# A change to a kernel

A Trainium2 kernel in raw Bass. Each change is traced through the code before it is run; then its result is given, and at the end why.

## The inputs

From the reference program:

~~~python
D_MODEL = 1024
BATCH = 1
SEQ = 256
DEPTH = 2
DEC_BATCH = 8
DEC_SEQ = 1
PAST_LEN = 1024
PAGE_SIZE = 128
BRANCH_W = D_MODEL // 2
HEAD_DIM = 64
ROPE_THETA = 500000.0
EPS = 1e-6
NEG = -1e30
FORCE = 1e9
Q_BLOCK = 128
HG_HEADS = 4
HG_K = BRANCH_W // HG_HEADS
HG_V = BRANCH_W // HG_HEADS
HG_CHUNK = 64
DSA_HEADS = BRANCH_W // HEAD_DIM
DSA_KV_HEADS = 2
IDX_HEADS = 8
IDX_DIM = 64
DSA_TOPK = 256
NSA_HEADS = BRANCH_W // HEAD_DIM
NSA_KV_HEADS = 2
CMP_BLOCK = 32
CMP_STRIDE = 16
CMP_HIDDEN = HEAD_DIM
SEL_BLOCK = 64
SEL_TOPN = 16
WINDOW = 512
DSA_KV_W = DSA_KV_HEADS * HEAD_DIM
NSA_KV_W = NSA_KV_HEADS * HEAD_DIM
IN_SPLITS = (
    HG_HEADS * HG_K, HG_HEADS * HG_K, HG_HEADS * HG_V, BRANCH_W,
    DSA_HEADS * HEAD_DIM, DSA_KV_W, DSA_KV_W, IDX_HEADS * IDX_DIM, IDX_DIM, IDX_HEADS, BRANCH_W,
    NSA_HEADS * HEAD_DIM, NSA_KV_W, NSA_KV_W, NSA_KV_W, NSA_KV_W, NSA_KV_W, NSA_KV_W, NSA_HEADS * 3, BRANCH_W,
    D_MODEL, D_MODEL, D_MODEL,
)
def setup_inputs(seed: int = 0) -> dict:
    key = jax.random.key(seed)
    ks = jax.random.split(key, 20)
    nrm = lambda k, shape, scale: scale * jax.random.normal(k, shape, jnp.float32)
    n_pages = PAST_LEN // PAGE_SIZE
    n_used = DEC_BATCH * n_pages
    n_phys = n_used + (n_used + 3) // 4
    page_table = jax.random.permutation(ks[2], n_phys)[:n_used].reshape(DEC_BATCH, n_pages).astype(jnp.int32)
    wc = min(WINDOW, PAST_LEN)
    return {
        'x_prompt': nrm(ks[0], (BATCH, SEQ, D_MODEL), 1.0),
        'x_sample': nrm(ks[1], (DEC_BATCH, DEC_SEQ, D_MODEL), 1.0),
        'cache_kv': nrm(ks[3], (DEPTH, n_phys, PAGE_SIZE, CACHE_W), 1.0),
        'page_table': page_table,
        'state_win': nrm(ks[4], (DEPTH, DEC_BATCH, wc, WIN_W), 1.0),
        'state_hgrn': nrm(ks[5], (DEPTH, DEC_BATCH, HG_HEADS, HG_K, HG_V), 0.3),
        'norm_g': 1.0 + nrm(ks[6], (DEPTH, D_MODEL), 0.02),
        'w_in': nrm(ks[7], (DEPTH, D_MODEL, IN_COLS), D_MODEL ** -0.5),
        'hgrn_lb_logits': nrm(ks[8], (DEPTH, HG_HEADS * HG_K), 0.5),
        'hgrn_onorm_g': 1.0 + nrm(ks[9], (DEPTH, HG_HEADS * HG_V), 0.02),
        'dsa_qk_norm_g': 1.0 + nrm(ks[10], (DEPTH, 2, HEAD_DIM), 0.02),
        'dsa_idx_k_norm_g': 1.0 + nrm(ks[11], (DEPTH, IDX_DIM), 0.02),
        'nsa_qk_norm_g': 1.0 + nrm(ks[12], (DEPTH, 4, HEAD_DIM), 0.02),
        'nsa_cmp_pe': nrm(ks[13], (DEPTH, 2, CMP_BLOCK, HEAD_DIM), 0.1),
        'nsa_cmp_w1': nrm(ks[14], (DEPTH, 2, CMP_BLOCK * HEAD_DIM, CMP_HIDDEN), (CMP_BLOCK * HEAD_DIM) ** -0.5),
        'nsa_cmp_b1': nrm(ks[15], (DEPTH, 2, CMP_HIDDEN), 0.01),
        'nsa_cmp_w2': nrm(ks[16], (DEPTH, 2, CMP_HIDDEN, HEAD_DIM), CMP_HIDDEN ** -0.5),
        'w_branch': nrm(ks[17], (DEPTH, 3, BRANCH_W, D_MODEL), BRANCH_W ** -0.5),
        'w_out': nrm(ks[18], (DEPTH, D_MODEL, D_MODEL), D_MODEL ** -0.5),
    }
def setup_inputs(seed=0):
    import zlib
    import numpy as np
    out = dict(_drawn_inputs(seed))
    spreads = {}
    factors = {'hgrn_onorm_g': 5.776,
     'dsa_qk_norm_g': 7.088,
     'dsa_idx_k_norm_g': 6.094,
     'nsa_qk_norm_g': 4.405,
     'nsa_cmp_pe': 5.228,
     'nsa_cmp_b1': 43.758}
    for name, (base, spread) in spreads.items():
        noise = np.random.default_rng([zlib.crc32(name.encode()), seed]).standard_normal(out[name].shape)
        drawn = base * np.exp(spread * noise) if base else spread * noise
        out[name] = jnp.asarray(drawn.astype(out[name].dtype))
    for name, factor in factors.items():
        out[name] = (out[name] * factor).astype(out[name].dtype)
    return out
~~~

## The kernel

This version passes the check below. Parts that the changes do not touch are left out, as marked.

~~~python
import numpy as np
import concourse.bass as bass
from concourse import mybir
from contextlib import ExitStack
F32 = mybir.dt.float32
I32 = mybir.dt.int32
ALU = mybir.AluOpType
ACT = mybir.ActivationFunctionType
AXX = mybir.AxisListType.X
D = 1024
LP = 256
NS = 8
LT = LP + NS
DEPTH = 2
PAST = 1024
PAGE = 128
NPG = PAST // PAGE
BW = D // 2
HD = 64
# ... lines 20 to 32 left out
GB = 4
# ... lines 34 to 43 left out
SLABS = [
    _pair("iq0", C_IQ, Z_IQ, 0), _pair("iq1", C_IQ, Z_IQ, 1),
    ("ikw", [(C_IK, HD), (C_IK, HD + NH)], [("T", Z_IK, 0, 128), ("T", Z_IW, 128, NH)]),
    ("dkv", [(C_DK, 256)], [("T", Z_DK, 0, 128), ("V", "rows", 128, 128, 128)]),
    ("n1", [(C_NCK, 256)], [("T", Z_NCK, 0, 128), ("T", Z_NCV, 128, 128)]),
    ("n2", [(C_NSK, 256)], [("T", Z_NSK, 0, 128), ("V", "rows", 128, 128, 704)]),
    ("n3", [(C_NWK, 256)], [("T", Z_NWK, 0, 128), ("V", "win", 128, 128, 128)]),
    ("n4", [(C_NBG, 24)], [("T", Z_NBG, 0, 24)]),
    _pair("dq0", C_DQ, Z_DQ, 0), _pair("dq1", C_DQ, Z_DQ, 1),
    _pair("nq0", C_NQ, Z_NQ, 0), _pair("nq1", C_NQ, Z_NQ, 1),
    ("hf0", [(C_HF, 256)], [("T", Z_HF, 0, 128), ("T", Z_HF + 1, 128, 128)]),
    ("hf1", [(C_HF + 256, 256)], [("T", Z_HF + 2, 0, 128), ("T", Z_HF + 3, 128, 128)]),
    ("hq0", [(C_HQ, 256)], [("T", Z_HQ, 0, 128), ("T", Z_HQ + 1, 128, 128)]),
    ("hq1", [(C_HQ + 256, 256)], [("T", Z_HQ + 2, 0, 128), ("T", Z_HQ + 3, 128, 128)]),
    ("hi0", [(C_HI, 256)], [("V", "hv", 0, 256, 0)]),
    ("hi1", [(C_HI + 256, 256)], [("V", "hv", 0, 256, 256)]),
# ... lines 60 to 87 left out
for _i, _n in enumerate(STREAM):
# ... lines 89 to 93 left out
for _n in FRONT + BACK + GATES:
    if _n in SLAB_OF:
        for _j, _job in enumerate(SLAB_OF[_n][2]):
            JOB_AT[_n, _j] = NJOB
            NJOB += 2 if _job[0] == "V" else 1
# ... lines 99 to 164 left out
def hybrid_step(nc, x_prompt, x_sample, cache_kv, page_table, state_win, state_hgrn, norm_g, w_in,
# ... lines 166 to 169 left out
    with ctx:
        def sb(name, shape, dt=F32):
            return ctx.enter_context(nc.sbuf_tensor(name, shape, dt))
        def sem(name):
            return ctx.enter_context(nc.semaphore(name))
# ... lines 175 to 200 left out
        lbl = sb("lbl", [128, DEPTH + 1, 4])
        lb = sb("lb", [128, 4])
        lb1 = sb("lb1", [128, 4])
        pt = sb("pt", [1, NS * NPG], I32)
# ... lines 205 to 209 left out
        arena = sb("arena", [128, ARENA])
        def at(off, *shape, rows=128):
            n = int(np.prod(shape))
            assert off + n <= ARENA, (off, shape)
            v = arena[0:rows, off:off + n]
            if len(shape) == 2:
                v = v.rearrange("p (a b) -> p a b", a=shape[0])
            if len(shape) == 3:
                v = v.rearrange("p (a b c) -> p a b c", a=shape[0], b=shape[1])
            if len(shape) == 4:
                v = v.rearrange("p (a b c d) -> p a b c d", a=shape[0], b=shape[1], c=shape[2])
# ... lines 221 to 232 left out
        ikst = at(14112, 2, NPG, HD)
        ikT = at(15136, 2, PAST, rows=HD)
        RD = at(17184, 2, 64)
        idxT = at(17312, NPG, NS)
# ... lines 237 to 242 left out
        S = at(14112, NS, 4, 128)
# ... lines 244 to 262 left out
        V = at(0, NS, NPG, 2, 128)
        cT = at(8192, 2, GB, PAST)
        Vw = at(16384, NS, 4, 128)
        kst = at(18432, 4, 512)
# ... lines 267 to 274 left out
        SS = [SSx[:, 1032 * a:1032 * a + n] for a, n in enumerate((PAST + 1, PAST + 1, WIN + 1))]
        hid = at(24824, 2, GB, NCS)
# ... lines 277 to 295 left out
        class Steps:
# ... lines 297 to 302 left out
            def before(self, r, step):
                assert self.lead
                return r * self.n + (self.steps.index(step) + 1)
            def mark(self, step):
                assert self.steps[self.done % len(self.steps)] == step, (step, self.steps, self.done)
                self.done += 1
# ... lines 309 to 322 stand in the diff
        norm_a = Steps("norm_a", ["rstd"])
# ... lines 324 to 336 left out
        skey_p = Steps("skey_p", ["T 0", "T 1", "dot 0", "dot 1"], lead=1)
        skey_a = Steps("skey_a", ["T 0", "T 1", "relu 0", "relu 1"])
# ... lines 339 to 347 left out
        at_a = Steps("at_a", ["e 0"] + sum([[f"e {u + 1}"] * (u < 5) + [f"pt {u}"] for u in U], []))
# ... lines 349 to 354 left out
        pg_p = Steps("pg_p", sum([[f"T {i}"] + [f"s {i - 1}"] * (i > 0) for i in range(NPG)], []) + ["s 7", "T win", "s win"], lead=1)
        pg_a = Steps("pg_a", [f"T {i}" for i in range(0, NPG, 2)] + ["T win"])
        pg_v = Steps("pg_v", ["q"] + [f"T {i}" for i in range(1, NPG, 2)], lead=1)
        dc_p = Steps("dc_p", sum([[f"h {g} 0", f"h {g} 1", f"ck {g}", f"cv {g}"] for g in range(2)], [])
# ... lines 359 to 380 left out
        def pair_half(v, g, src):
            return (v.rearrange("p k (j g c) -> p k j g c", j=2, g=2)[:, :, :, g, :],
                    src.rearrange("p k (j c) -> p k j c", j=2))
        def slab_sources(name, l):
            v = slab_view(name)
            wl = w_in[bass.ds(l, 1), :, :].rearrange("a (p k) c -> p (a k) c", k=KD)
            if name in SLAB_OF:
                out, o = [], 0
                for g, (col, width) in enumerate(SLAB_OF[name][1]):
                    src = wl[:, :, col:col + width]
                    if name[:2] in PAIRS:
                        out.append(pair_half(v, g, src))
                    else:
                        out.append((v[:, :, o:o + width], src))
# ... lines 395 to 400 left out
            if name[0] == "b":
                wb = w_branch[bass.ds(l, 1), a, :, 512 * i:512 * i + 512]
                if a == 0:
                    return [(v[:, :, :], wb.rearrange("a (j p) d -> p (a j) d", j=4))]
                w = wb.rearrange("a (g j p) d -> g p (a j) d", g=2, j=4)
# ... lines 406 to 420 stand in the diff
            sp.dma_start(xp[:, :, :], x_prompt[0].rearrange("(t p) d -> p t d", t=2)).then_inc(x_in, 16)
            sp.dma_start(xs[:, :], x_sample.rearrange("s o d -> s (o d)")).then_inc(x_in, 16)
            for i in range(DEPTH):
                sp.dma_start(lbl[:, i, :], hgrn_lb_logits[i].rearrange("(h k) -> k h", h=4)).then_inc(x_in, 16)
# ... lines 425 to 431 stand in the diff
                    at_ = STREAM.index(name)
                    if at_ >= NSLOT:
                        old = STREAM[at_ - NSLOT]
                        if old in SLAB_OF:
# ... lines 436 to 442 stand in the diff
                sp.dma_start(gx[:, :], norm_g[l1, :].rearrange("a (p k) -> p (a k)", k=KD)).then_inc(small_in, 16)
                sp.dma_start(gho[:, :], hgrn_onorm_g[l1, :].rearrange("a (h v) -> v (a h)", h=4)).then_inc(small_in, 16)
                sp.dma_start(gains_row[0:2, :], dsa_qk_norm_g[l1].rearrange("a g d -> (a g) d")).then_inc(small_in, 16)
                sp.dma_start(gains_row[2:3, :], dsa_idx_k_norm_g[l1]).then_inc(small_in, 16)
                sp.dma_start(gains_row[3:7, :], nsa_qk_norm_g[l1].rearrange("a g d -> (a g) d")).then_inc(small_in, 16)
                sp.dma_start(pe_row[:, :, :], nsa_cmp_pe[l1].rearrange("a k s d -> s (a k) d")).then_inc(small_in, 16)
                for h in halves:
                    sp.dma_start(b1[h, :], nsa_cmp_b1[l1].rearrange("a k d -> d (a k)")).then_inc(small_in, 16)
                    sp.dma_start(w2[h, :, h], nsa_cmp_w2[l1].rearrange("a k c d -> c (a k) d")).then_inc(small_in, 16)
# ... lines 452 to 468 stand in the diff
                sp.wait_ge(sidx_v.sem, sidx_v(l, "new"))
                for h in range(4):
                    sp.dma_start(S[:, :, h, :], state_hgrn[l1, :, h].rearrange("a s k v -> k (a s) v")).then_inc(S_in, 16)
                for name in GATES + STREAM[len(SLABS):len(SLABS) + 1]:
                    send(name)
                for kv, w in enumerate((w1, w1v)):
                    if kv:
                        sp.wait_ge(w1v_zero, l + 1)
                    for h in halves:
                        sp.dma_start(w[h, :, h], nsa_cmp_w1[l1, kv].rearrange("a (s d) c -> d (a s) c", d=HD)).then_inc(w1_in[kv], 16)
                sp.wait_ge(hg_p.sem, hg_p(l, "od"))
# ... lines 480 to 501 stand in the diff
        @block.gpsimd
        def _(pool):
            nc.gpsimd.memset(w1[:, :, :], 0.0)
            nc.gpsimd.memset(w2[:, :, :], 0.0)
            nc.gpsimd.memset(QF[:, :, :], 0.0)
# ... lines 507 to 516 stand in the diff
                pool.dma_start(one(s_rows[l1, :, 0, :]), row[0:NS, 2, :]).then_inc(rows_out, 16)
                pool.dma_start(one(s_win[l1, :, WIN - 1, :]), wrow[0:NS, 2, :]).then_inc(rows_out, 16)
# ... lines 519 to 530 stand in the diff
                for kv, z in enumerate((Z_NCK, Z_NCV)):
                    for i in range(2):
                        nc.gpsimd.tensor_copy(XW[:, kv, i, 0:NCP, :], Z[:, z, i * CS:i * CS + NCP * CS].rearrange("p (n c) -> p n c", c=CS))
                        nc.gpsimd.tensor_copy(XW[:, kv, i, NCP, :], peT[:, kv, i * CS:(i + 1) * CS])
# ... lines 535 to 549 stand in the diff
            pool.wait_ge(x_ready, DEPTH + 1)
# ... lines 551 to 553 left out
        def is_T(job):
            return job[0] != "V"
        @block.tensor
        def _(pe):
            mm = nc.tensor.matmul
            pe.wait_ge(consts_in, 16)
# ... lines 560 to 569 stand in the diff
                last.then_inc(norm_p.sem, norm_p.mark("small"))
# ... lines 571 to 579 left out
                def project(name, only=None):
# ... lines 581 to 584 left out
                    for j, job in enumerate(jobs):
# ... lines 586 to 605 left out
                for name in FRONT:
# ... lines 607 to 621 left out
                    for i in range(n):
# ... lines 623 to 629 stand in the diff
                    for z, r, o, b in ((Z_DK, 128, 0, 0), (Z_IK, HD, 128, 0), (Z_NCK, 128, 192, 0), (Z_NCV, 128, 320, 0),
                                       (Z_NSK, 128, 0, 1), (Z_NWK, 128, 128, 1)):
# ... lines 632 to 638 stand in the diff
                for h in range(NH):
# ... lines 640 to 645 left out
                pe.wait_ge(sidx_v.sem, sidx_v(l, "iwd"))
# ... lines 647 to 663 stand in the diff
                    for u in range(2):
                        pe.wait_ge(skey_a.sem, skey_a(r, f"T {u}"))
                        pe.wait_ge(skey_v.sem, skey_v.before(r, f"sum {u}"))
                        for i in range(NPG):
                            cols = bass.ds((s2 * 2 + u) * NH, NH)
                            last = mm(ps[:, 6 + u, i * NH:i * NH + NH], ikT[:, u, i * 128:i * 128 + 128], QF[0:HD, 0, cols],
                                      start=True, stop=True)
                        last.then_inc(skey_p.sem, skey_p.mark(f"dot {u}"))
                pe.wait_ge(skey_v.sem, skey_v(l * (NS // 2) + (NS // 2 - 1), "sum 1"))
                for i in range(NPG):
# ... lines 674 to 751 left out
                for u in range(6):
                    if u < 5:
                        if u >= 1:
                            pe.wait_ge(at_a.sem, at_a(l, f"pt {u - 1}"))
# ... lines 756 to 766 left out
                    pe.wait_ge(at_a.sem, at_a(l, f"pt {u}"))
# ... lines 768 to 776 left out
                for kv in range(2):
                    pe.wait_ge(w1_in[kv], l * 32 + 32)
                    for i in range(CB):
                        last = mm(ps[0:16, kv, 0:128], XW[:, kv, i // CS, :, i % CS], w1s[kv][:, i, :], start=(i == 0), stop=(i == CB - 1))
# ... lines 781 to 787 stand in the diff
                    if kv == 0:
# ... lines 789 to 808 left out
                pe.wait_ge(gsel_in, l * 16 + 16)
# ... lines 810 to 816 left out
                    mm(ps[0:ROWS, i, :], K("zeros"), cst[:, 0:512], start=True, stop=False)
# ... lines 818 to 825 stand in the diff
                            if i == 0:
# ... lines 827 to 830 left out
                            last.then_inc(pg_p.sem, pg_p.mark(f"s {i}"))
                        def copied(i):
                            steps = pg_v if i % 2 else pg_a
                            return steps.sem, steps(r, f"T {i}")
                        for i in range(NPG):
                            pe.wait_ge(page_in[i % 4], (r * 2 + (i // 4 + 1)) * 32)
                            if i >= 2:
                                pe.wait_ge(*copied(i - 2))
                            for c in range(4):
                                last = nc.tensor.transpose(ps[:, 5 + i % 2, c * 128:c * 128 + 128], kst[:, i % 4, c * 128:c * 128 + 128], ident)
                            last.then_inc(pg_p.sem, pg_p.mark(f"T {i}"))
                            if i:
                                page_scores(i - 1)
                        page_scores(NPG - 1)
# ... lines 845 to 847 left out
                        last.then_inc(pg_p.sem, pg_p.mark("T win"))
                        pe.wait_ge(pg_a.sem, pg_a(r, "T win"))
                        mm(ps[0:ROWS, 4, :], QP[:, 1, :], KTw.rearrange("p t c -> p (t c)"), start=False, stop=False)\
                            .then_inc(pg_p.sem, pg_p.mark("s win"))
                    for kv in range(2):
                        for i in range(CB):
                            last = mm(ps[:, 7 - 2 * kv, 0:GB * NCS].rearrange("p (b n) -> p b n", b=GB), w1s[kv][:, i, :],
                                      cT[:, kv, :, i:i + CS * (NCS - 1) + 1:CS], start=(i == 0), stop=(i == CB - 1))
                        last.then_inc(dc_p.sem, dc_p.mark(f"h {g} {kv}"))
                    pe.wait_ge(dc_a.sem, dc_a(l, f"h {g} 0"))
                    mm(ps[:, 6, 0:GB * NCS], w2[:, 0, :], hid[:, 0], start=True, stop=True).then_inc(dc_p.sem, dc_p.mark(f"ck {g}"))
                    pe.wait_ge(dc_a.sem, dc_a(l, f"h {g} 1"))
                    for b in range(GB):
                        last = mm(ps[0:NCS, 7, b * 128:b * 128 + 128], hid[:, 1, b, :], w2[:, 1, :], start=True, stop=True)
                    last.then_inc(dc_p.sem, dc_p.mark(f"cv {g}"))
                for i in range(5):
                    last = mm(ps[0:ROWS, i, 0:64], K("zeros"), cst[:, 0:64], start=False, stop=True)
                last.then_inc(dc_p.sem, dc_p.mark("scores"))
                pe.wait_ge(dc_a.sem, dc_a(l, "cv 1"))
                for b in range(NS):
# ... lines 868 to 884 stand in the diff
                for a in range(3):
# ... lines 886 to 897 stand in the diff
                for a in range(3):
# ... lines 899 to 913 stand in the diff
                            mm(ps[0:ROWS, banks[a], 0:128], PTx[b % 2][:, a * NPG + i, :], V[:, b, i, a, :], start=False, stop=end and i == NPG - 1)
                    for i in range(4):
# ... lines 916 to 922 stand in the diff
                def arrived(name):
# ... lines 924 to 926 left out
                for a in range(3):
                    for i in range(4):
                        v = arrived(f"m{a}{i}")
# ... lines 930 to 939 left out
                    for i in range(2):
                        v = arrived(f"b{a}{i}")
# ... lines 942 to 949 left out
                for i in range(4):
                    v = arrived(f"o{i}")
# ... lines 952 to 962 left out
        def _(act):
# ... lines 964 to 966 left out
            act.wait_ge(lb_v, 1)
# ... lines 968 to 974 stand in the diff
                    A(squares[:, t, :], xp[:, t, :], ACT.Square, accum_out=sa[:, t:t + 1])
# ... lines 976 to 983 left out
                def evacuate(name, only=None):
                    for j, job in enumerate(SLAB_OF[name][2]):
# ... lines 986 to 989 left out
                        src = ps[0:min(job[3], 128), n % 2, 0:LT]
                        if name[:2] == "hf":
                            A(fT[:, job[1] - Z_HF, :], src, ACT.Sigmoid)
                            A(kT[:, job[1] - Z_HF, :], src, ACT.Sigmoid, scale=-1.0).then_inc(proj_free, 1)
                            continue
                        if job[0] == "Y":
                            A(Y[:, job[1] // 4, job[1] % 4, :], src, ACT.Silu).then_inc(proj_free, 1)
                            continue
                        if job[0] == "T":
                            A(Z[0:job[3], job[1], :], src, ACT.Silu if name[:2] == "hq" else ACT.Copy).then_inc(proj_free, 1)
# ... lines 1000 to 1038 left out
                act.wait_ge(sidx_p.sem, sidx_p(l, "iwb"))
# ... lines 1040 to 1046 stand in the diff
                        copy(ikT[:, u, :].rearrange("p (b c) -> p b c", b=2), ps[0:HD, 2 + 2 * u:4 + 2 * u, :]).then_inc(skey_a.sem, skey_a.mark(f"T {u}"))
                    for u in range(2):
                        act.wait_ge(skey_p.sem, skey_p(r, f"dot {u}"))
# ... lines 1050 to 1096 left out
                for u in range(6):
# ... lines 1098 to 1104 left out
                    copy(PT, ps[:, 3 * (u % 2):3 * (u % 2) + 3, :]).then_inc(at_a.sem, at_a.mark(f"pt {u}"))
# ... lines 1106 to 1120 left out
                act.wait_ge(cp_p.sem, cp_p(l, "t"))
# ... lines 1122 to 1128 stand in the diff
                            x = ps[:, 5, :].rearrange("p (c x) -> p c x", c=4)
                            copy(KT[:, 0], x[:, 0:4:3, :])
                            copy(cT[:, :, bass.ds(b, 1), i * 128:i * 128 + 128].rearrange("p k b c -> p k (b c)"), x[:, 1:3, :])\
                                .then_inc(pg_a.sem, pg_a.mark(f"T {i}"))
                        act.wait_ge(pg_p.sem, pg_p(r, "T win"))
                        copy(KTw, ps[:, 7, :].rearrange("p (t x) -> p t x", t=4)).then_inc(pg_a.sem, pg_a.mark("T win"))
                    for kv in range(2):
                        act.wait_ge(dc_p.sem, dc_p(l, f"h {g} {kv}"))
                        A(hid[:, kv].rearrange("p b n -> p (b n)"), ps[:, 7 - 2 * kv, 0:GB * NCS], ACT.Silu, bias=hbias[:, kv:kv + 1])\
                            .then_inc(dc_a.sem, dc_a.mark(f"h {g} {kv}"))
                    act.wait_ge(dc_p.sem, dc_p(l, f"ck {g}"))
                    copy(ckd[:, g * GB:(g + 1) * GB].rearrange("p b n -> p (b n)"), ps[:, 6, 0:GB * NCS]).then_inc(dc_a.sem, dc_a.mark(f"ck {g}"))
                    act.wait_ge(dc_p.sem, dc_p(l, f"cv {g}"))
                    copy(CV[0:NCS, g * GB:(g + 1) * GB].rearrange("p b n -> p (b n)"), ps[0:NCS, 7, :]).then_inc(dc_a.sem, dc_a.mark(f"cv {g}"))
                act.wait_ge(dc_p.sem, dc_p(l, "scores"))
# ... lines 1144 to 1150 left out
                act.wait_ge(dc_p.sem, dc_p(l, "t cmp"))
                copy(PTc[0:NCS, :], ps[0:NCS, 6, 0:ROWS]).then_inc(dc_a.sem, dc_a.mark("t cmp"))
                act.wait_ge(dc_v.sem, dc_v(l, "masked"))
                for a, n in enumerate((PAST + 1, PAST + 1, WIN + 1)):
                    A(SS[a][0:ROWS, 0:n], SS[a][0:ROWS, 0:n], ACT.Exp, bias=st[0:ROWS, 43 + a:44 + a], accum_out=sa[0:ROWS, 43 + a:44 + a])
                act.drain().then_inc(dc_a.sem, dc_a.mark("e"))
                act.wait_ge(dc_p.sem, dc_p(l, "PT"))
# ... lines 1158 to 1169 left out
        def _(ve):
# ... lines 1171 to 1175 left out
            ve.memset(lbl[:, DEPTH, :], 0.0)
# ... lines 1177 to 1182 left out
            RED(st[:, 0:4], lbl[:, 0:DEPTH, :].rearrange("p l h -> p h l"), AXX, ALU.max)
            ve.drain()
            TT(lbl[:, 0:DEPTH, :], lbl[:, 0:DEPTH, :], st[:, 0:4].unsqueeze(1).to_broadcast([128, DEPTH, 4]), ALU.subtract).then_inc(lb_v, 1)
            ve.wait_ge(lb_a, 1)
            RED(st[:, 0:4], lbl[:, 0:DEPTH, :].rearrange("p l h -> p h l"), AXX, ALU.add)
# ... lines 1188 to 1190 left out
            TT(lbl[:, 0:DEPTH, :], lbl[:, 0:DEPTH, :], st[:, 4:8].unsqueeze(1).to_broadcast([128, DEPTH, 4]), ALU.mult)
# ... lines 1192 to 1198 stand in the diff
                TS(T1[0:NS, 2, 0:NS], ident[0:NS, 0:NS], sa[0:NS, 2:3], None, ALU.mult).then_inc(norm_v.sem, norm_v.mark("diag"))
# ... lines 1200 to 1227 left out
                for g, h in enumerate(halves):
# ... lines 1229 to 1232 left out
                for i, z in enumerate((Z_DK, Z_NSK, Z_NWK)):
# ... lines 1234 to 1242 left out
                for h in range(NH):
                    ve.wait_ge(pidx_a.sem, pidx_a(l, f"relu {h}"))
                    for t, c in enumerate((slice(0, 128), slice(128, 384))):
# ... lines 1246 to 1260 left out
                TT(i2, i2, K("seq_rows", NS), ALU.mult)
# ... lines 1262 to 1268 stand in the diff
                        ve.wait_ge(skey_a.sem, skey_a(r, f"relu {u}"))
                        rd = RD[:, u, :].rearrange("p (i h) -> p i h", i=NPG)
                        TT(rd, rd, iwB[:, bass.ds(s * NH, NH)].unsqueeze(1).to_broadcast([128, NPG, NH]), ALU.mult)
                        ve.drain()
                        RED(idxT[:, :, bass.ds(s, 1)], rd, AXX, ALU.add).then_inc(skey_v.sem, skey_v.mark(f"sum {u}"))
# ... lines 1274 to 1295 left out
                def decays(i):
# ... lines 1297 to 1307 left out
                    else:
                        b = cb.rearrange("p h (c t) -> p h c t", c=4)
                        o = d.rearrange("p h (c t) -> p h c t", c=4)
                        T = lambda c: tot[:, :, c:c + 1].to_broadcast([128, 4, 64])
                        m = 4 if i == 8 else 2
                        TT(o[:, :, 0:m, :], tot[:, :, 0:m].unsqueeze(3).to_broadcast([128, 4, m, 64]), b[:, :, 0:m, :], ALU.subtract)
                        if i == 7:
                            TC(o[:, :, 2, :], b[:, :, 2, :])
                            TT(o[:, :, 3, :], b[:, :, 3, :], T(2), ALU.add)
                            ve.drain()
                            TT(o[:, :, 0, :], o[:, :, 0, :], T(1), ALU.add)
                        else:
# ... lines 1320 to 1322 left out
                            TT(o[:, :, 2, :], o[:, :, 2, :], T(3), ALU.add)
# ... lines 1324 to 1351 left out
                ve.wait_ge(S_in, l * 64 + 64)
# ... lines 1353 to 1430 left out
                for g, r in enumerate(halves):
# ... lines 1432 to 1444 left out
                    ve.drain().then_inc(cp_v.sem, cp_v.mark(f"gb {i}"))
# ... lines 1446 to 1452 stand in the diff
                        TS(QP[:, :, :], QC[:, :, bass.ds(s * ROWS, ROWS)], 1.0, None, ALU.mult).then_inc(pg_v.sem, pg_v.mark("q"))
                        for i in range(1, NPG, 2):
                            ve.wait_ge(pg_p.sem, pg_p(r, f"T {i}"))
                            x = ps[:, 6, :].rearrange("p (c x) -> p c x", c=4)
                            TC(KT[:, 1], x[:, 0:4:3, :])
                            TS(cT[:, :, bass.ds(b, 1), i * 128:i * 128 + 128].rearrange("p k b c -> p k (b c)"), x[:, 1:3, :], 1.0, None,
                               ALU.mult)
                            ve.drain().then_inc(pg_v.sem, pg_v.mark(f"T {i}"))
                ve.memset(PTcx, 0.0)
                ve.wait_ge(dc_p.sem, dc_p(l, "s cmp"))
# ... lines 1463 to 1474 left out
                ve.wait_ge(dc_p.sem, dc_p(l, "imp"))
                d17 = dr[0:ROWS, 0:NSEL]
                TC(d17, ps[0:ROWS, 5, 0:NSEL]).then_inc(dc_v.sem, dc_v.mark("imp"))
                ve.wait_ge(dc_p.sem, dc_p(l, "group imp"))
# ... lines 1479 to 1491 left out
                ve.wait_ge(dc_p.sem, dc_p(l, "new"))
# ... lines 1493 to 1519 left out
                ve.wait_ge(dc_p.sem, dc_p(l, "PT"))
# ... lines 1521 to 1531 left out
                for a, bank in enumerate((0, 1, 5)):
# ... lines 1533 to 1535 left out
                ve.wait_ge(dc_p.sem, dc_p(l, "oT"))
                for gg, r in enumerate(halves):
                    o = ps[:, 6, 0:4 * ROWS].rearrange("p (a s g j) -> p a g j s", a=4, g=2, j=4)[r, :, gg]
                    TT(Y[r, 1, :, seq_cols], Y[r, 1, :, seq_cols], o[:, 0], ALU.mult)
                    for c, a in enumerate((3, 1, 2)):
# ... lines 1541 to 1566 left out
                TT(lb[:, :], lb[:, :], lbl[:, bass.ds(l + 1, 1), :].rearrange("p a h -> p (a h)"), ALU.add)
# ... lines 1568 to 1572 left out
_INS = ['x_prompt', 'x_sample', 'cache_kv', 'page_table', 'state_win', 'state_hgrn', 'norm_g', 'w_in',
        'hgrn_lb_logits', 'hgrn_onorm_g', 'dsa_qk_norm_g', 'dsa_idx_k_norm_g', 'nsa_qk_norm_g', 'nsa_cmp_pe',
        'nsa_cmp_w1', 'nsa_cmp_b1', 'nsa_cmp_w2', 'w_branch', 'w_out']
_OUTS = [(1, LP, D), (NS, 1, D), (DEPTH, 1, LP, CW), (DEPTH, 1, LP, 256), (DEPTH, 1, 4, 128, 128),
         (DEPTH, NS, 1, CW), (DEPTH, NS, WIN, 256), (DEPTH, NS, 4, 128, 128)]
def kernel(**inputs):
# ... lines 1579 to 1587 left out
    for name, a in given.items():
        arrays[f"in_{name}_dram"] = a
        args.append(nc.dram_tensor(f"in_{name}_dram", a.shape, _mybir.dt.from_np(a.dtype), kind="ExternalInput").ap())
    for i, shape in enumerate(_OUTS):
        args.append(nc.dram_tensor(f"out_{i}_dram", shape, _mybir.dt.float32, kind="ExternalOutput").ap())
# ... lines 1593 to 1595 left out
~~~

## The check

Each version is built for the chip and then run in the instruction-level simulator with its race detector on. The run must end, and the outputs must be finite and agree with the reference within bounds. A version can fail by a data race, a semaphore race, a deadlock, NaN or inf, wrong values, a read of memory that it has not written, or a refusal by the build. The simulator fills memory that was never written with NaN and refuses most reads of bytes that still belong to an earlier tile. The race detector takes semaphore waits and drains, with what follows from them, as order. Queue order serves between TensorE's matmuls and transposes, except in the row-tile case below; on another engine it does not order a compute instruction's write after an earlier compute instruction's read, whatever the distance. It also counts as data races, when nothing orders them, two engines on one PSUM bank and 32-partition quadrant, reads included; two matmuls from different row tiles of one tiling mode into one bank and quadrant; and two Pool instructions in which different Q7 cores both read or both write the same 16 partitions, the cores being counted from each operand's start partition. A wait on an engine's compute instruction covers its earlier compute instructions. Most reads of SBUF or PSUM bytes last written under another tensor's name are refused, padding included.

## Change 1, to the kernel above

~~~diff
--- before.py
+++ after.py
@@ -309,14 +309,13 @@
                 return 1
         consts_in, x_in, pages_in, small_in = sem("consts_in"), sem("x_in"), sem("pages_in"), sem("small_in")
         w1_in = [sem(f"w1_in{i}") for i in range(2)]
-        S_in, gsel_in, v_in, v1_in = sem("S_in"), sem("gsel_in"), sem("v_in"), sem("v1_in")
+        S_in, gsel_in, v_in = sem("S_in"), sem("gsel_in"), [sem(f"v_in{i}") for i in range(2)]
         slab_in = [sem(f"slab_in{i}") for i in range(NSLOT)]
-        ik_in = [sem(f"ik_in{i}") for i in range(2)]
+        ik_in = [[sem(f"ik_in{u}{i}") for i in range(2)] for u in range(2)]
         page_in = [sem(f"page_in{i}") for i in range(4)]
         win_in, rows_out, hg_out, y_out, win_out = (sem("win_in"), sem("rows_out"), sem("hg_out"), sem("y_out"),
                                                     sem("win_out"))
         init_done, w1v_zero, windows = sem("init_done"), sem("w1v_zero"), sem("windows")
-        waited = sem("waited")
         x_ready = sem("x_ready")
         lb_v, lb_a = sem("lb_v"), sem("lb_a")
         proj_ready, proj_free = sem("proj_ready"), sem("proj_free")
@@ -406,15 +405,35 @@
                 return [(v[h, :, :], w[g]) for g, h in enumerate(halves)]
             wo = w_out[bass.ds(l, 1), :, 256 * i:256 * i + 256]
             return [(v[:, :, :], wo.rearrange("a (k p) c -> p (a k) c", k=KD))]
-        def holds(engine):
-            engine.sem_inc(waited, 1)
-        def load_values(engine, arrived, l1, s, kinds):
+        def page_numbers(engine, odd):
+            return {(s, i): engine.value_load(pt[0:1, s * NPG + i:s * NPG + i + 1], min_val=0, max_val=cache_kv.shape[1] - 1)
+                    for s in range(NS) for i in range(odd, NPG, 2)}
+        def page_rows(l, page):
+            return cache_kv[bass.ds(l, 1), bass.ds(page, 1), :, :].rearrange("a b p c -> p (a b) c")[:, 0]
+        def load_index_keys(engine, l, pages):
+            for s in range(NS):
+                u, r = s % 2, l * (NS // 2) + s // 2
+                engine.wait_ge(skey_p.sem, skey_p.before(r, f"T {u}"))
+                for i in range(NPG):
+                    if (s, i) in pages:
+                        engine.dma_start(ikst[:, u, i, :], page_rows(l, pages[s, i])[:, 256:320]).then_inc(ik_in[u][i % 2], 16)
+        def load_keys(engine, l, s, pages):
+            r = l * NS + s
             for i in range(NPG):
-                page = engine.value_load(pt[0:1, bass.ds(s * NPG + i, 1)], min_val=0, max_val=cache_kv.shape[1] - 1)
-                pg = cache_kv[l1, bass.ds(page, 1), :, :].rearrange("a b p c -> p (a b) c")
-                for a in kinds:
-                    c = (128, 704)[a]
-                    engine.dma_start(V[:, bass.ds(s, 1), i, a, :].rearrange("p a c -> p (a c)"), pg[:, 0, c:c + 128]).then_inc(arrived, 16)
+                if (s, i) in pages:
+                    pg = page_rows(l, pages[s, i])
+                    engine.wait_ge(pg_p.sem, pg_p(r, f"T {i - 4}") if i >= 4 else pg_p.before(r, f"T {i + 4}"))
+                    engine.dma_start(kst[:, i % 4, 0:128], pg[:, 0:128]).then_inc(page_in[i % 4], 16)
+                    engine.dma_start(kst[:, i % 4, 128:512], pg[:, 320:704]).then_inc(page_in[i % 4], 16)
+        def load_values(engine, l, s, pages):
+            for i in range(NPG):
+                if (s, i) in pages:
+                    pg = page_rows(l, pages[s, i])
+                    for a, c in enumerate((128, 704)):
+                        engine.dma_start(V[:, s, i, a, :], pg[:, c:c + 128]).then_inc(v_in[i % 2], 16)
+        def window_values(engine, l, s):
+            sw = state_win[l, s].rearrange("(t p) c -> p t c", t=4)
+            engine.dma_start(Vw[:, s, :, :], sw[:, :, 128:256]).then_inc(v_in[1], 16)
         @block.sync
         def _(sp):
             sp.dma_start(cst[:, :], const).then_inc(consts_in, 16)
@@ -425,7 +444,8 @@
             sp.dma_start(pt[:, :], page_table.rearrange("(o a) b -> o (a b)", o=1)).then_inc(pages_in, 16)
             sp.wait_ge(pages_in, 16)
             sp.wait_ge(init_done, 2)
-            with sp.Fori(0, DEPTH) as l:
+            pages = page_numbers(sp, 0)
+            for l in range(DEPTH):
                 l1 = bass.ds(l, 1)
                 def send(name):
                     slot = SLOT_AT[name][0]
@@ -436,7 +456,6 @@
                             sp.wait_ge(proj_ready, l * NJOB + LAST_JOB[old])
                         else:
                             sp.wait_ge(ga_p.sem, ga_p(l, LAST_USE[old]))
-                        holds(sp)
                     for dst, src in slab_sources(name, l):
                         sp.dma_start(dst, src).then_inc(slab_in[slot], 16)
                 sp.wait_ge(x_ready, l + 1)
@@ -452,17 +471,7 @@
                 for name in FRONT:
                     if name in SLAB_OF:
                         send(name)
-                with sp.Fori(0, NS // 2) as s2:
-                    r = l * (NS // 2) + s2
-                    for u in range(2):
-                        for i in range(NPG):
-                            if i == 0:
-                                holds(sp)
-                            page = sp.value_load(pt[0:1, bass.ds((s2 * 2 + u) * NPG + i, 1)], min_val=0, max_val=cache_kv.shape[1] - 1)
-                            if i == 0:
-                                sp.wait_ge(skey_p.sem, skey_p.before(r, f"T {u}"))
-                            src = cache_kv[l1, bass.ds(page, 1), :, :].rearrange("a b p c -> p (a b) c")[:, 0, 256:320]
-                            sp.dma_start(ikst[:, u, i, :], src).then_inc(ik_in[u], 16)
+                load_index_keys(sp, l, pages)
                 for name in BACK:
                     if name in SLAB_OF:
                         send(name)
@@ -480,22 +489,17 @@
                 sp.wait_ge(hg_out, l * 32 + 32)
                 sp.dma_start(gsel[0:24], gate_rows.rearrange("r (n c) -> r n c", n=12)).then_inc(gsel_in, 16)
                 sp.wait_ge(cp_v.sem, cp_v(l, "prompt done"))
-                holds(sp)
-                with sp.Fori(0, NS) as s:
+                for s in range(NS):
                     r = l * NS + s
-                    for i in range(NPG):
-                        page = sp.value_load(pt[0:1, bass.ds(s * NPG + i, 1)], min_val=0, max_val=cache_kv.shape[1] - 1)
-                        pg = cache_kv[l1, bass.ds(page, 1), :, :].rearrange("a b p c -> p (a b) c")
-                        sp.wait_ge(pg_p.sem, pg_p(r, f"T {i - 4}") if i >= 4 else pg_p.before(r, f"T {i + 4}"))
-                        sp.dma_start(kst[:, i % 4, 0:128], pg[:, 0, 0:128]).then_inc(page_in[i % 4], 16)
-                        sp.dma_start(kst[:, i % 4, 128:512], pg[:, 0, 320:704]).then_inc(page_in[i % 4], 16)
+                    load_keys(sp, l, s, pages)
                     sw = state_win[l1, bass.ds(s, 1), :, :].rearrange("a b (t p) c -> p (a b t) c", t=4)
                     sp.wait_ge(pg_p.sem, pg_p.before(r, "T win"))
                     sp.dma_start(kws[:, :, :], sw[:, :, 0:128]).then_inc(win_in, 16)
+                    if s < GB:
+                        load_values(sp, l, s, pages)
                 sp.wait_ge(dc_p.sem, dc_p(l, "h 1 1"))
-                holds(sp)
-                with sp.Fori(GB, NS) as s:
-                    load_values(sp, v1_in, l1, s, (0,))
+                for s in range(GB, NS):
+                    load_values(sp, l, s, pages)
                 for name in STREAM[len(SLABS) + 1:]:
                     send(name)
             sp.wait_ge(y_out, 32)
@@ -507,10 +511,12 @@
             nc.gpsimd.memset(QC[:, :, :], 0.0)
             pool.drain().then_inc(init_done, 1)
             pool.wait_ge(pages_in, 16)
-            with pool.Fori(0, DEPTH) as l:
+            pages = page_numbers(pool, 1)
+            for l in range(DEPTH):
                 l1 = bass.ds(l, 1)
                 one = lambda ap: ap.rearrange("a t c -> (a t) c")
                 pool.wait_ge(rows_a.sem, rows_a(l, "rows"))
+                load_index_keys(pool, l, pages)
                 for t in range(2):
                     pool.dma_start(one(p_rows[l1, 0, t * 128:t * 128 + 128, :]), row[:, t, :]).then_inc(rows_out, 16)
                     pool.dma_start(one(p_win[l1, 0, t * 128:t * 128 + 128, :]), wrow[:, t, :]).then_inc(rows_out, 16)
@@ -519,12 +525,10 @@
                 pool.dma_start(s_win[l1, :, 0:WIN - 1, :].rearrange("a s w c -> (a s) w c"),
                                state_win[l1, :, 1:WIN, :].rearrange("a s w c -> (a s) w c")).then_inc(win_out, 16)
                 pool.wait_ge(proj_ready, (l + 1) * NJOB)
-                holds(pool)
                 for h, other in (halves, halves[::-1]):
                     nc.gpsimd.memset(w1v[h, :, other], 0.0)
                 pool.drain().then_inc(w1v_zero, 1)
                 pool.wait_ge(hg_a.sem, hg_a(l, "sfin"))
-                holds(pool)
                 pool.dma_start(p_hgrn[l1, 0].rearrange("a h k v -> k (a h) v"), cb[:, :, 0:128]).then_inc(hg_out, 16)
                 pool.wait_ge(hg_v.sem, hg_v(l, "sn 3"))
                 pool.dma_start(s_hgrn[l1].rearrange("a s h k v -> k (a s) h v"), S[:, :, :, :]).then_inc(hg_out, 16)
@@ -535,15 +539,15 @@
                 pool.drain().then_inc(windows, 1)
                 pool.wait_ge(cp_v.sem, cp_v(l, "prompt done"))
                 pool.wait_ge(rows_out, l * 96 + 96)
-                for g in range(2):
-                    if g:
-                        pool.wait_ge(dc_p.sem, dc_p(l, "h 1 1"))
-                    holds(pool)
-                    with pool.Fori(g * GB, (g + 1) * GB) as s:
-                        s1 = bass.ds(s, 1)
-                        load_values(pool, v_in, l1, s, (1,) if g else (0, 1))
-                        sw = state_win[l1, s1, :, :].rearrange("a b (t p) c -> p (a b t) c", t=4)
-                        pool.dma_start(Vw[:, s1, :, :].rearrange("p a t c -> p (a t) c"), sw[:, :, 128:256]).then_inc(v_in, 16)
+                for s in range(NS):
+                    load_keys(pool, l, s, pages)
+                    if s < GB:
+                        load_values(pool, l, s, pages)
+                        window_values(pool, l, s)
+                pool.wait_ge(dc_p.sem, dc_p(l, "h 1 1"))
+                for s in range(GB, NS):
+                    load_values(pool, l, s, pages)
+                    window_values(pool, l, s)
             pool.wait_ge(rows_out, DEPTH * 96)
             pool.wait_ge(win_out, DEPTH * 16)
             pool.wait_ge(hg_out, DEPTH * 32)
@@ -560,10 +564,9 @@
             pe.wait_ge(init_done, 2)
             for steps in (skey_p, pg_p):
                 pe.sem_inc(steps.sem, steps.n)
-            with pe.Fori(0, DEPTH) as l:
+            for l in range(DEPTH):
                 pe.wait_ge(small_in, l * 160 + 160)
                 pe.wait_ge(x_ready, l + 1)
-                holds(pe)
                 nc.tensor.transpose(ps[0:HD, 7, 0:7], gains_row[0:7, :], ident[0:7, 0:7])
                 for kv in range(2):
                     last = nc.tensor.transpose(ps[0:HD, 7, 8 + CB * kv:8 + CB * (kv + 1)], pe_row[:, kv, :], ident[0:CB, 0:CB])
@@ -623,7 +626,6 @@
                         last = mm(ps[:, 2 + i, 0:LT], K("rot"), Z[:, z + i, :], start=True, stop=True)
                     last.then_inc(grp_p.sem, grp_p.mark(f"rot {name}"))
                 pe.wait_ge(grp_v.sem, grp_v(l, "zr nq"))
-                holds(pe)
                 for t in range(3):
                     n = 128 if t < 2 else NS
                     cols = slice(t * 128, t * 128 + n)
@@ -632,7 +634,6 @@
                         last = nc.tensor.transpose(ps[0:n, 2 + 2 * t + b, o:o + r], Z[0:r, z, cols], ident[0:r, 0:r])
                 last.then_inc(rows_p.sem, rows_p.mark("rows"))
                 pe.wait_ge(rows_a.sem, rows_a(l, "rows"))
-                holds(pe)
                 for t in range(2):
                     last = nc.tensor.transpose(ps[:, 2, t * NH:t * NH + NH], Z[0:NH, Z_IW, t * 128:t * 128 + 128], ident[0:NH, 0:NH])
                 last.then_inc(pidx_p.sem, pidx_p.mark("iw"))
@@ -647,17 +648,15 @@
                 mm(ps[:, 3, 0:64], ones[0:NS, :], iwD.rearrange("p s h -> p (s h)"), start=True, stop=True)\
                     .then_inc(sidx_p.sem, sidx_p.mark("iwb"))
                 pe.wait_ge(sidx_a.sem, sidx_a(l, "iwb"))
-                holds(pe)
                 mm(ps[0:NS, 3, 0:64], Z[0:HD, Z_IK, seq_cols], QF[0:HD, 0, :], start=True, stop=True)\
                     .then_inc(sidx_p.sem, sidx_p.mark("new"))
                 pe.wait_ge(sidx_a.sem, sidx_a(l, "new"))
                 pe.wait_ge(pidx_a.sem, pidx_a(l, f"relu {NH - 1}"))
-                holds(pe)
-                with pe.Fori(0, NS // 2) as s2:
+                for s2 in range(NS // 2):
                     r = l * (NS // 2) + s2
                     for u in range(2):
-                        pe.wait_ge(ik_in[u], (r + 1) * NPG * 16)
-                        holds(pe)
+                        for i in range(2):
+                            pe.wait_ge(ik_in[u][i], (r + 1) * NPG // 2 * 16)
                         for i in range(NPG):
                             last = nc.tensor.transpose(ps[0:HD, 2 + 2 * u + i // 4, (i % 4) * 128:(i % 4) * 128 + 128], ikst[:, u, i, :], ident)
                         last.then_inc(skey_p.sem, skey_p.mark(f"T {u}"))
@@ -781,7 +780,6 @@
                     last.then_inc(cp_p.sem, cp_p.mark(f"h {kv}"))
                 for kv in range(2):
                     pe.wait_ge(cp_a.sem, cp_a(l, f"h {kv}"))
-                    holds(pe)
                     nc.tensor.transpose(ps[:, 2 + kv, 0:16], hc[:, kv, :], ident[0:16, 0:16]).then_inc(cp_p.sem, cp_p.mark(f"hT {kv}"))
                 for kv in range(2):
                     pe.wait_ge(cp_a.sem, cp_a(l, f"hid {kv}"))
@@ -818,8 +816,7 @@
                 for g in range(2):
                     if g:
                         pe.wait_ge(dc_a.sem, dc_a(l, f"cv {g - 1}"))
-                    holds(pe)
-                    with pe.Fori(g * GB, (g + 1) * GB) as s:
+                    for s in range(g * GB, (g + 1) * GB):
                         r = l * NS + s
                         def page_scores(i):
                             pe.wait_ge(*copied(i))
@@ -868,17 +865,13 @@
                     last = mm(ps[0:ROWS, 5, 0:NCS], QC[:, 1, b * ROWS:(b + 1) * ROWS], ckd[:, b, :], start=(b == 0), stop=(b == NS - 1))
                 last.then_inc(dc_p.sem, dc_p.mark("s cmp"))
                 pe.wait_ge(dc_v.sem, dc_v(l, "n cmp"))
-                holds(pe)
                 nc.tensor.transpose(ps[0:NCS, 6, 0:ROWS], sc4[0:ROWS, 0:NCS], ident[0:ROWS, 0:ROWS]).then_inc(dc_p.sem, dc_p.mark("t cmp"))
                 pe.wait_ge(dc_a.sem, dc_a(l, "t cmp"))
-                holds(pe)
                 mm(ps[0:ROWS, 5, 0:NSEL], PTc[0:NCS, :], K("cover", NCS), start=True, stop=True).then_inc(dc_p.sem, dc_p.mark("imp"))
                 pe.wait_ge(dc_v.sem, dc_v(l, "ptx cmp"))
-                holds(pe)
                 for b in range(NS):
                     mm(ps[0:ROWS, 7, 0:128], PTcx[:, b * ROWS:(b + 1) * ROWS], CV[0:NCS, b, :], start=(b == 0), stop=(b == NS - 1))
                 pe.wait_ge(dc_v.sem, dc_v(l, "imp"))
-                holds(pe)
                 mm(ps[0:ROWS, 5, 0:NSEL], K("group_sum", ROWS), dr[0:ROWS, 0:NSEL], start=True, stop=True)\
                     .then_inc(dc_p.sem, dc_p.mark("group imp"))
                 ex = K("seq_rows", NS)
@@ -886,12 +879,10 @@
                     mm(ps[0:ROWS, 6, a * NS:a * NS + NS], QF[:, 1 + min(a, 1), :], kn[:, a, :], start=True, stop=True)
                 mm(ps[0:ROWS, 6, 32:33], ex, work[:, PAST:PAST + 1], start=True, stop=True)
                 pe.wait_ge(dc_a.sem, dc_a(l, "scores"))
-                holds(pe)
                 for i in range(2):
                     last = mm(ps[0:ROWS, i, :], ex, work[:, i * 512:i * 512 + 512], start=True, stop=True)
                 last.then_inc(dc_p.sem, dc_p.mark("new"))
                 pe.wait_ge(dc_v.sem, dc_v(l, "new p"))
-                holds(pe)
                 for i in range(20):
                     src = SS[i // 8][0:ROWS, (i % 8) * 128:(i % 8) * 128 + 128]
                     nc.tensor.transpose(ps[:, 2 + i // 8, (i % 8) * ROWS:(i % 8) * ROWS + ROWS], src, ident[0:ROWS, 0:ROWS])
@@ -899,15 +890,13 @@
                     last = nc.tensor.transpose(ps[0:NS, 6, a * ROWS:(a + 1) * ROWS], dr[0:ROWS, 24 + a * NS:24 + (a + 1) * NS], ident[0:ROWS, 0:ROWS])
                 last.then_inc(dc_p.sem, dc_p.mark("PT"))
                 pe.wait_ge(dc_a.sem, dc_a(l, "PT"))
-                holds(pe)
                 banks = (0, 1, 5)
                 for a, bank in enumerate(banks):
                     mm(ps[0:ROWS, bank, 0:128], pn8[0:NS, a, :], vn[:, a, :], start=True, stop=False)
-                pe.wait_ge(v_in, (l + 1) * (GB * 3 * NPG + NS) * 16)
-                pe.wait_ge(v1_in, (l + 1) * GB * NPG * 16)
+                pe.wait_ge(v_in[0], (l + 1) * NS * NPG * 16)
+                pe.wait_ge(v_in[1], (l + 1) * (NS * NPG + NS) * 16)
                 for b in range(NS):
                     pe.wait_ge(dx_v.sem, dx_v(l, f"x {b}"))
-                    holds(pe)
                     end = b == NS - 1
                     for i in range(NPG):
                         for a in range(2):
@@ -916,7 +905,6 @@
                         last = mm(ps[0:ROWS, banks[2], 0:128], PTx[b % 2][:, 2 * NPG + i, :], Vw[:, b, i, :], start=False, stop=end and i == 3)
                     last.then_inc(dx_p.sem, dx_p.mark(f"x {b}"))
                 pe.wait_ge(dc_v.sem, dc_v(l, "scaled"))
-                holds(pe)
                 for a in range(4):
                     last = nc.tensor.transpose(ps[:, 6, a * ROWS:(a + 1) * ROWS], so[0:ROWS, a, :], ident[0:ROWS, 0:ROWS])
                 last.then_inc(dc_p.sem, dc_p.mark("oT"))
@@ -968,7 +956,7 @@
             A(lbl[:, 0:DEPTH, :], lbl[:, 0:DEPTH, :], ACT.Exp).then_inc(lb_a, 1)
             act.sem_inc(proj_free, 2)
             act.wait_ge(x_in, 64)
-            with act.Fori(0, DEPTH) as l:
+            for l in range(DEPTH):
                 act.wait_ge(x_ready, l + 1)
                 squares = at(18208, 3, D)
                 for t in range(2):
@@ -1040,7 +1028,7 @@
                 copy(iwB[:, :], ps[:, 3, 0:64], IW_SCALE).then_inc(sidx_a.sem, sidx_a.mark("iwb"))
                 act.wait_ge(sidx_p.sem, sidx_p(l, "new"))
                 A(i2, ps[0:NS, 3, 0:64], ACT.Relu).then_inc(sidx_a.sem, sidx_a.mark("new"))
-                with act.Fori(0, NS // 2) as s2:
+                for s2 in range(NS // 2):
                     r = l * (NS // 2) + s2
                     for u in range(2):
                         act.wait_ge(skey_p.sem, skey_p(r, f"T {u}"))
@@ -1122,7 +1110,7 @@
                 copy(PTC[0:NCP].rearrange("p h t -> p (h t)").rearrange("p (b c) -> p b c", b=4), ps[0:NCP, 0:4, :]).then_inc(cp_a.sem, cp_a.mark("t"))
                 A(nbs[0:24, :], Z[0:24, Z_NBG, :], ACT.Exp, scale=-1.0).then_inc(cp_a.sem, cp_a.mark("nb"))
                 for g in range(2):
-                    with act.Fori(0, GB) as b:
+                    for b in range(GB):
                         r = l * NS + (b + g * GB)
                         for i in range(0, NPG, 2):
                             act.wait_ge(pg_p.sem, pg_p(r, f"T {i}"))
@@ -1192,7 +1180,7 @@
             for steps in (skey_v, pg_v):
                 ve.sem_inc(steps.sem, steps.n)
             ve.drain().then_inc(x_ready, 1)
-            with ve.Fori(0, DEPTH) as l:
+            for l in range(DEPTH):
                 ve.wait_ge(norm_a.sem, norm_a(l, "rstd"))
                 for t in range(2):
                     TS(T1[:, t, 0:128], ident, sa[:, t:t + 1], None, ALU.mult)
@@ -1262,7 +1250,7 @@
                 ve.drain()
                 RED(work[:, PAST:PAST + 1], i2, AXX, ALU.add)
                 ve.drain().then_inc(sidx_v.sem, sidx_v.mark("new"))
-                with ve.Fori(0, NS // 2) as s2:
+                for s2 in range(NS // 2):
                     r = l * (NS // 2) + s2
                     for u in range(2):
                         s = s2 * 2 + u
@@ -1446,7 +1434,7 @@
                 TT(Y[:, 2, :, 0:LP], Y[:, 2, :, 0:LP], OC[:, 0], ALU.mult)
                 ve.drain().then_inc(cp_v.sem, cp_v.mark("prompt done"))
                 for g in range(2):
-                    with ve.Fori(0, GB) as b:
+                    for b in range(GB):
                         s = b + g * GB
                         r = l * NS + s
                         ve.wait_ge(pg_p.sem, pg_p.before(r, "s win"))
~~~

### Trace

**Step 1. The hunks.**
- Semaphores: `v1_in` and `waited` go; `v_in` becomes two; `ik_in` becomes 2x2.
- Helpers: `holds` goes; `page_numbers`, `page_rows`, `load_index_keys`, `load_keys`, `load_values` and `window_values` are new.
- SP: 32 page values are loaded up front, even pages only, and the layer, index, key and value loops are unrolled. V for s < 4 moves into the key loop.
- Pool: odd pages of `ikst`, `kst` and `V`, plus `Vw`. Index keys now precede the row stores.
- PE: loops unrolled, `holds` removed, new waits on `ik_in[u][i]` and `v_in[0..1]`.
- ACT and DVE: `Fori` becomes `range`.

**Step 2. `ik_in` counts.** `.then_inc(ik_in[u][i % 2], 16)`: each u takes one s per pair, so each parity gets 4 DMAs, 64 per round. PE waits `(r + 1) * NPG // 2 * 16`, which Python reads as ((r+1)*8//2)*16. r=0 gives 64, r=3 gives 256, r=7 gives 512. Parity 0 comes only from SP and parity 1 only from Pool. Can round r+1 fill round r's count? Its DMAs follow `skey_p.before(r, f"T {u}")`, which follows PE's own wait. The counts are exact.

**Step 3. `ikst` lifetime.** `ikst` at 14112..15136 lies inside `S` and the top of `V`. Pool first writes it after `rows_a(l, "rows")`, which follows PE's transposes behind `x_ready`; in layer 1 that follows layer 0's V reads in PE's queue and the work behind `x_ready`. The later load of `S` is ordered as before by what PE has done, and PE waits both parities before its transposes, so odd pages are covered the same way as even ones.

**Step 4. Pool's new order: a deadlock?** Row stores now queue behind index keys, whose last waits need T 0 and T 1 of the third pair. PE reaches those with `ik_in` (SP and Pool), ACT and DVE. Does any of them need `rows_out`? The only printed waits on it are Pool's. ACT's lines between the row evacuation and `relu` are left out, so this rests on the printed lines. `w1v_zero`, `windows` and `hg_out` are all wanted after the index part. `proj_ready (l + 1) * NJOB` needs PE past skey, which Pool has then already fed. No cycle shows.

**Step 5. Key slots.** Page i uses slot i % 4, so SP owns slots 0 and 2 and Pool 1 and 3. Each page adds 32, two pages per slot per sequence. PE waits `(r * 2 + (i // 4 + 1)) * 32`: r=0, i=1 wants 32; i=5 wants 64; r=7, i=7 wants 512; r=15, i=7 wants 1024. All match. Overwrite: i=5 waits T 1; i=1 of the next r waits `before(r, "T 5")`. At r=0 PE's initial `sem_inc(steps.sem, steps.n)` satisfies it. Circular wait: T 4 needs SP's page 4, which needs T 0; T 5 needs Pool's page 5, which needs T 1. The engines advance together.

**Step 6. V written by SP without `rows_out`.** Pool waits `rows_out, l * 96 + 96` before its V writes; SP does not, yet now writes V at 0..8192 for s < 4. Could it run over a row store still reading? For s=0, `load_keys(sp, ...)` at i=6 waits `pg_p(r, "T 2")`. PE issues T 2 after T 1, and T 1 waited `page_in[1]`, which only Pool's DMA raises, and Pool issued that after `rows_out`. So Pool's wait reaches SP through PE before the first V write. The same chain carries Pool's earlier drain of `XW`. SP also waited `hg_out` itself.

**Step 7. Other V and Vw overlaps.** V for s ≥ 4 is 8192..16384, the bytes of `cT`; Vw for s ≥ 4 is 18432..20480, exactly `kst`. Both engines first wait `dc_p(l, "h 1 1")`, marked on the matmul after every `cT` read and every `kst` transpose; those transposes had waited both engines' DMAs. Vw for s < 4 is 16384..18432 and touches `S` up to 18208, which `s_hgrn` reads. Pool has no `hg_out` wait of its own before it, but now its first Vw write follows `load_keys(pool, 0)`, whose i=5 and i=7 wait T 1 and T 3; T 0 needs SP's page 0, issued after SP waited `hg_out, l * 32 + 32`. That is ordered.

**Step 8. `v_in` counts.** Per layer SP makes 8*4*2 = 64 DMAs on `v_in[0]`; PE waits `(l + 1) * NS * NPG * 16` = 1024, then 2048. Pool makes 64 plus 8 windows = 72; PE waits 1152, then 2304. Layer 1's increments follow `prompt done` of layer 1, long after PE's layer 0 wait. They agree.

**Step 9. `holds`.** It only raised `waited`, and no printed line waits on that. Is a removed `holds` an order? The waits around them stay in the same queue, and passages such as `copied(i - 2)` already go straight from wait to transpose. Nothing data-bearing goes with it.

**Step 10. Unrolling.** `mark` checks `self.done % len(self.steps)`, so repeated tracing fits: 16 rounds of `pg_p`, 8 of `skey_p`. Integer `l`, `s`, `b` are legal in `bass.ds` and as indices; `V[:, s, i, a, :]` is [128,128], as is `pg[:, c:c + 128]`, and `state_win[l, s]` gives [128,4,128] to match Vw. Python state in the left-out lines that would miscount on a second trace cannot be seen.

**Step 11. Page values.** Each of SP and Pool keeps 32 loaded values live. Pool waits `pages_in, 16` first, as does SP, so `pt` is written. Does this exhaust registers? The Trainium skill does not say how many a sequencer has. The old SP code called `value_load` 16 + 8 + 8 = 32 times too, though inside loops. A refusal here is possible but not shown.

**Step 12. Weighing.** No certain fault is met. The residual risks are register room in the builder and a left-out wait on `rows_out` before the index loop. The riskiest new access is SP's write of V for s < 4, closed by `engine.wait_ge(pg_p.sem, pg_p(r, f"T {i - 4}") ...)` at i = 6 through Pool's `page_in[1]`. The forecast is a pass.

Verdict before the run: it passes the check (chance of passing: 76 in 100).

### Result

The version passed the check. It also gave the right result on a Trainium2 chip.

## Why change 1 passed

A near version failed with a data race:

~~~text
RaceCondition: Single-core race (core 0)
WRITE(arena) without proper synchronization with prior op READ(arena) which is PE instruction #1379, but this WRITE is only synchronized with PE instructions through #1375. The current op is SDMA packets on SWDGE queue 0 (qPoolDynamic) engines 0,1,2,3,4,5,6,7,8,9,10,11,12,13,14,15 (#117 on engine 0).
Prior Instruction I-6087 :  PE Matmult out=[dt.float32@ps_set+2688:[[4096, 128], [1, 128]]] in=[dt.float32@cst_set:[[3032, 128], [1, 128]], dt.float32@arena_set+18560:[[27600, 128], [1, 128]]] start_tensor_calc=True stop_tensor_calc=True is_transpose=True tile_size=(128, 128) tile_position=(0, 0) 
[cut]
~~~

From that version to this one:

~~~diff
--- before.py
+++ after.py
@@ -544,8 +544,9 @@
                     if s < GB:
                         load_values(pool, l, s, pages)
-                    window_values(pool, l, s)
+                        window_values(pool, l, s)
                 pool.wait_ge(dc_p.sem, dc_p(l, "h 1 1"))
                 for s in range(GB, NS):
                     load_values(pool, l, s, pages)
+                    window_values(pool, l, s)
             pool.wait_ge(rows_out, DEPTH * 96)
             pool.wait_ge(win_out, DEPTH * 16)
~~~

The rule comes from the message and the check: a DMA write needs a path of semaphore waits or drains from every earlier compute instruction's read of its bytes.

The tightest place is `Vw` for s ≥ 4. `Vw = at(16384, NS, 4, 128)` puts it at 18432..20480, exactly the bytes of `kst = at(18432, 4, 512)`. In the passing version `window_values` for s < `GB` touches only 16384..18432. The rest follows `pool.wait_ge(dc_p.sem, dc_p(l, "h 1 1"))`, which PE marks after its last `kst` transpose of the layer.

The near version called `window_values` for every s inside the key loop. The message's read is a transpose from arena 18560 into ps 2688: `kst` slot 0, columns 128 to 256, into bank 5, so c = 1 of an even page. The writer is an SWDGE DMA, Pool's queue. Likely the pair is the s = 4 window (18432..18944) against T 4 of that sequence: Pool's last wait in `load_keys` is T 3, at i = 7, which fits an order reaching only #1375 and a read at #1379. The message names neither s nor the page.

A DMA that lands early would replace keys still to be transposed; that outcome on a chip is not run. The passing version was right on the chip.

The trace in hindsight. Step 7 decided it: it found `Vw` for s ≥ 4 to be "exactly `kst`" and closed it with `h 1 1`, the wait the near version's windows did not stand behind. Step 12 ranked SP's early V write as riskier; step 6 closes that through Pool's `page_in[1]`. No step that bears on the forecast is false; step 1 lists `load_values` as new, but the diff removes an earlier function of that name and rewrites it. The counts recompute: 64 per `ik_in` round, 1024 at the last key page, 1024 and 1152 on `v_in`. Step 3 on the later `S` load, step 4 on `rows_out`, step 9 on `waited` and step 10 on Python state rest partly on left-out lines. The pass settles step 11's doubt about 32 live page values per engine, and step 4's about a cycle, for this build.

To carry over. When loads are split between two DMA-issuing engines and hoisted into an earlier loop, compute each destination's byte range per iteration and check that a semaphore wait on the issuing engine covers the last read of any buffer sharing those bytes.
